# A change to a kernel

A Trainium2 kernel in raw Bass. Each change is traced through the code before it is run; then its result is given, and at the end why.

## The inputs

From the reference program:

~~~python
D_MODEL = 1024
BATCH = 1
SEQ = 512
DEPTH = 1
DEC_BATCH = 8
DEC_SEQ = 4
PAST_LEN = 2048
PAGE_SIZE = 128
SSM_WIDTH = D_MODEL // 2
SSM_GROUP = 16
SSM_GROUPS = SSM_WIDTH // SSM_GROUP
SSM_STATE = 64
NSA_HEADS = 8
HEAD_DIM = 64
NSA_WIDTH = NSA_HEADS * HEAD_DIM
NSA_KV = 2
NSA_REP = NSA_HEADS // NSA_KV
KV_WIDTH = NSA_KV * HEAD_DIM
BLK = 64
N_SEL = 16
WINDOW = 512
Q_CHUNK = 64
ROT_DIM = HEAD_DIM // 4
ROPE_THETA = 500000.0
MEM_LEN = 256
X_HEADS = 4
X_HEAD_DIM = 128
X_WIDTH = X_HEADS * X_HEAD_DIM
D_FF = 4 * D_MODEL
N_IN = SSM_WIDTH + NSA_WIDTH + 6 * KV_WIDTH + 3 * NSA_HEADS + 2 * D_MODEL
EPS = 1e-6
NEG_INF = -1e30
FORCE_SCORE = 1e4
F32 = jnp.float32
kernel_name = 'hybrid_s5_nsa_decode_step'
~~~

The reference program's inputs, by name, type and shape:

~~~text
x_prompt: float32 [1, 512, 1024]
x_sample: float32 [8, 4, 1024]
cache_nsa_kv: float32 [1, 160, 128, 4, 2, 64]
cache_win_kv: float32 [1, 8, 512, 2, 2, 64]
state_ssm: float32 [1, 8, 32, 64, 2]
cache_mem_kv: float32 [1, 8, 256, 2, 4, 128]
page_table: int32 [8, 16]
mem_prompt: float32 [1, 256, 1024]
g_mix_pre: float32 [1, 1024]
w_in: float32 [1, 1024, 3864]
ssm_lam_re: float32 [1, 32, 64]
ssm_lam_im: float32 [1, 32, 64]
ssm_log_dt: float32 [1, 32]
ssm_b_re: float32 [1, 32, 64, 16]
ssm_b_im: float32 [1, 32, 64, 16]
ssm_c_re: float32 [1, 32, 16, 64]
ssm_c_im: float32 [1, 32, 16, 64]
ssm_d: float32 [1, 512]
w_glu: float32 [1, 512, 512]
b_glu: float32 [1, 512]
cmp_pe_k: float32 [1, 64, 64]
w_cmpk1: float32 [1, 4096, 64]
w_cmpk2: float32 [1, 64, 64]
cmp_pe_v: float32 [1, 64, 64]
w_cmpv1: float32 [1, 4096, 64]
w_cmpv2: float32 [1, 64, 64]
w_br_ssm: float32 [1, 512, 1024]
w_br_nsa: float32 [1, 512, 1024]
w_out: float32 [1, 1024, 1024]
g_mix_post: float32 [1, 1024]
g_x_pre: float32 [1, 1024]
g_mem: float32 [1, 1024]
w_xq: float32 [1, 1024, 512]
w_xk: float32 [1, 1024, 512]
w_xv: float32 [1, 1024, 512]
w_xo: float32 [1, 512, 1024]
g_x_post: float32 [1, 1024]
g_mlp_pre: float32 [1, 1024]
w_up: float32 [1, 1024, 4096]
w_down: float32 [1, 4096, 1024]
g_mlp_post: float32 [1, 1024]
~~~

## The kernel

This version passes the check below. Parts that the changes do not touch are left out, as marked.

~~~python
import math
from contextlib import ExitStack
import numpy as np
import concourse.bass as bass
from concourse import mybir
F32 = mybir.dt.float32
F32R = mybir.dt.float32r
I32 = mybir.dt.int32
ALU = mybir.AluOpType
ACT = mybir.ActivationFunctionType
AX = mybir.AxisListType
P = 128
D = 1024
KD = D // P
TP, DB, DQ = 512, 8, 4
TS = DB * DQ
TOK = TP + TS
HALF = TOK // 2
NT = 5
PAST, PAGE = 2048, 128
PAGES = PAST // PAGE
# ... lines 22 to 28 left out
NH, HD, NKV, REP = 8, 64, 2, 4
BLK, NSEL = 64, 16
NBLK = PAST // BLK
WIN = 512
# ... lines 33 to 41 left out
NG2 = 2
# ... lines 43 to 75 left out
    for gg in range(NG2):
# ... lines 77 to 82 left out
    sp = np.zeros((TS, NG2, P))
    for gg in range(NG2):
# ... lines 85 to 91 left out
def hybrid_decoder_layer(nc, A, O):
# ... lines 93 to 97 left out
    with ctx:
        sems = {}
        def sem(name):
            if name not in sems:
                sems[name] = ctx.enter_context(nc.semaphore(name))
            return sems[name]
        ACOLS = 52904
# ... lines 105 to 107 left out
        with nc.sbuf_tensor("below_br", [P, BR_AT], F32):
            with nc.sbuf_tensor("rounded_br", [P, 4096], F32R) as rounded_br:
                with nc.sbuf_tensor("below_lo", [P, MN_LO - BR_AT - 4096], F32):
                    with nc.sbuf_tensor("rounded_lo", [P, 2048], F32R) as rounded_lo:
                        with nc.sbuf_tensor("below_hi", [P, MN_HI - MN_LO - 2048], F32):
                            with nc.sbuf_tensor("rounded_hi", [P, 2048], F32R) as rounded_hi:
# ... lines 114 to 120 left out
        def place(cols, at=None):
            if at is None:
                at = top[0]
                top[0] += cols
            assert at + cols <= ACOLS and not at < ZS < at + cols, (at, cols)
            return upper[:, at - ZS:at - ZS + cols] if at >= ZS else arena[:, at:at + cols]
# ... lines 127 to 133 left out
        br_hi, br_lo = (rounded_br[:, i * 2048:i * 2048 + 2048].rearrange("p (k t) -> p k t", k=8) for i in range(2))
        actT = place(KD * TOK).rearrange("p (k t) -> p k t", k=KD)
# ... lines 136 to 139 left out
        qT = place(REP * TOK).rearrange("p (r t) -> p r t", r=REP)
        kT = place(2 * TOK).rearrange("p (b t) -> p b t", b=2)
        gtk = place(NT * 24).rearrange("p (t c) -> p t c", t=NT)
        hz = place(2 * 2 * 68 * 2).rearrange("p (v g n h) -> p v g n h", v=2, g=2, n=68)
        kcT = place(272)
# ... lines 145 to 152 left out
        R = top[0]
        def C(name):
            o, n = _C[name]
            return consts[:, o:o + n]
        ident = C("ident")
# ... lines 158 to 162 left out
        psum = ctx.enter_context(nc.psum_tensor("banks", [P, 8, 512], F32))
        def bank(b, cols=512, at=0, rows=P):
            return psum[0:rows, b, at:at + cols]
# ... lines 166 to 170 left out
        eps = sm(1)
# ... lines 172 to 174 left out
        pv = sm(44)
# ... lines 176 to 208 left out
        h0raw = sm(256)
# ... lines 210 to 218 left out
        CU = 4
# ... lines 220 to 232 left out
        SP_PAGES = 9
# ... lines 234 to 245 left out
        kv_pg = place(4 * PAGES * 256, R + 9216).rearrange("p (k b n c) -> p k b n c", k=4, b=4, n=4)
        KV_AT = (0, 2, 1, 3)
# ... lines 248 to 250 left out
        imp = place(32, R + 2816)
        selm = place(32, R + 2848)
        pcs = place(32, R + 2880)
# ... lines 254 to 259 stand in the diff
        rk2 = place(900, R + 3900)
        so_sb = place(P, R + 9080)
        s_sel = place(PAST + TS, R + 5176)
# ... lines 263 to 272 stand in the diff
        gA = [[place(NA, att0 + m * NA) for m in range(KD)], [place(NA, R + 2048 + m * NA) for m in range(KD)]]
        gB = [[place(NB, att0 + at) for at in (2048, 2336, 2624, 3840, 4128, 4416, 4704, 2912)],
              [place(NB, at) for at in (att0 + 3200, att0 + 3488)] + [place(NB, R + 4096 + m * NB) for m in range(6)]]
        assert 3488 + NB <= 3840 and 4704 + NB <= 5 * D and KD * NA <= 2 * D
# ... lines 277 to 283 left out
        mn_hi, mn_lo = (a[:, :].rearrange("p (k t) -> p k t", k=KD) for a in (rounded_hi, rounded_lo))
# ... lines 285 to 395 left out
        index = {name: i for i, (name, _) in enumerate(chunks)}
        arrived, _n = [], [0] * RING
        for i, (_, parts) in enumerate(chunks):
# ... lines 399 to 437 left out
        def split_freed(n):
# ... lines 439 to 441 left out
            if kind == "gate":
                return sem("lin_done"), unit["gate", 15] + 1
# ... lines 444 to 488 left out
        def store(eng, dst, src):
            eng.dma_start(dst, src).then_inc(outs_done, 16)
# ... lines 491 to 501 left out
        once = {
            "tensor":
                "vecs_T lam_T h0_T c_T lags_mm lags_T z_mm hfin_T "
# ... lines 505 to 512 stand in the diff
            "gpsimd":
                "x_zeroed ones_set mhalf_set eps_set kc_zeroed zrow_set UM_padded w1a_zeroed w1b_zeroed qbd_zeroed qz_zeroed",
        }
        step_of = {n: (f"{e}_steps_done", i + 1) for e, names in once.items() for i, n in enumerate(names.split())}
        signalled = {}
        def step(name):
            return sem(step_of[name][0]), step_of[name][1]
        def signal(ins, name, n=1):
            if name in step_of:
                s, at = step_of[name]
                assert signalled.get(s, 0) == at - 1, (name, signalled)
                signalled[s] = at
                ins.then_inc(sem(s), 1)
            else:
                ins.then_inc(sem(name), n)
        class Own:
            def __init__(self, eng, name):
                self.eng, self.sem, self.n = eng, sem(name), 0
# ... lines 531 to 533 left out
            def wait(self):
                self.eng.wait_ge(self.sem, self.n)
# ... lines 536 to 540 left out
        def page_numbers(eng, first, n=8):
            return [eng.value_load(page_ids[0:1, bass.ds(first + i, 1)], min_val=0, max_val=NPOOL - 1)
                    for i in range(n)]
        def known_pages(eng, seqs, first, last):
            return {(q, p): eng.value_load(page_ids[0:1, q * PAGES + p:q * PAGES + p + 1], min_val=0, max_val=NPOOL - 1)
                    for q in seqs for p in range(first, last)}
        def raw_relaid(eng, j):
            for half in range(2):
                eng.wait_ge(sem(f"relaid_{half}"), j + 1)
        def raw_pages(eng, j, known, first, last, arrived):
            if j == 2 or j == 3:
                eng.wait_ge(*step("h_ready"))
            elif j in (0, 1, 6):
                eng.wait_ge(*freed(index[(("gate", 4), ("gate", 5), ("glu", 0))[(0, 1, 6).index(j)]]))
# ... lines 555 to 558 left out
            for p in range(first, last):
                page = known[q, p] if (q, p) in known else known_pages(eng, (q,), p, p + 1)[q, p]
# ... lines 561 to 563 left out
        def relay(eng, copy, j, half):
            u, k, slot = j // 4, j % 4, raw_slot(j)
            eng.wait_ge(sem(f"rows_in_{slot}"), 16 + 16 * SP_PAGES * raw_loads(j))
            eng.wait_ge(sem(f"more_rows_in_{slot}"), 16 * (PAGES - SP_PAGES) * raw_loads(j))
            if u:
# ... lines 569 to 574 stand in the diff
            if gg:
                eng.wait_ge(sem("page_values"), 4 * (gg - 1) + kc + 1)
            elif kc == 0:
                raw_relaid(eng, 13)
            else:
                eng.wait_ge(sem("cmp_done"), 2 * CU - (kc == 2))
            for b in range(4):
                q = gg * 4 + b
                for i in range(4):
                    p = kc * 4 + i
                    page = known[q, p] if (q, p) in known else known_pages(eng, (q,), p, p + 1)[q, p]
                    eng.dma_start(kv_pg[:, KV_AT[kc], b, i:i + 1, :],
                                  A["cache_nsa_kv"][0][bass.ds(page, 1), :, 2:4].rearrange("n p z g d -> p n (z g d)"))\
                        .then_inc(sem(f"kv_in_{kc}"), 16)
        block = ctx.enter_context(nc.Block())
        @block.sync
        def _(sp):
# ... lines 592 to 603 left out
            sp.dma_start(ident, A["consts"][:, 0:P]).then_inc(sem("ident_in"), 16)
# ... lines 605 to 614 left out
            sp.dma_start(x_a[0:TS, 4, :], A["x_sample"].rearrange("b q c -> (b q) c")).then_inc(sem("rows_in_4"), 16)
# ... lines 616 to 637 left out
            def store_gate(m):
                sp.wait_ge(sem("lin_out"), 2 * (unit[("gate", m)] + 1))
# ... lines 640 to 645 left out
            known = known_pages(sp, range(4), 0, SP_PAGES)
# ... lines 647 to 653 left out
            for n, j in enumerate(RAW_ORDER):
# ... lines 655 to 669 left out
                if j in (8, 9, 10):
                    known.update(known_pages(sp, (j - 3,), 0, SP_PAGES))
                if j in (10, 12):
                    sp.wait_ge(sem("cmp_done"), 3 + (j == 12))
# ... lines 674 to 687 stand in the diff
                    sp.wait_ge(sem("s_mm"), gg * 20 + b + 1)
                    sp.dma_start(keys_page(b, 4), w[0]).then_inc(sem(f"k_win_{b}"), 16)
# ... lines 690 to 693 left out
            sp.wait_ge(sem("snew_mm"), NG2)
            for t in range(2):
                sp.dma_start(memx[:, t, :], A["mem_prompt"][0, t * P:(t + 1) * P, :]).then_inc(sem("mem_in"), 16)
            sp.wait_ge(sem("nsa_s_out"), NG2)
# ... lines 698 to 708 left out
            def keys(b):
                if b >= 3:
                    sp.wait_ge(sem("kxs_T"), b - 2)
                sp.dma_start(kslots[b % 3], A["cache_mem_kv"][0, b, :, 0].rearrange("(t p) h d -> p t (h d)", p=P))\
                    .then_inc(sem(f"k_win_{b % 3}"), 16)
            def x_again(t):
                if t < 4:
                    sp.dma_start(x[:, t, :], A["x_prompt"][0, t * P:(t + 1) * P, :]).then_inc(sem("mem_in" if t < 2 else "x2_in"), 16)
                else:
                    sp.dma_start(x[0:TS, 4, :], A["x_sample"].rearrange("b q c -> (b q) c")).then_inc(sem("x2_in"), 16)
# ... lines 719 to 735 left out
            for b in range(DB):
                if b == 4:
                    sp.wait_ge(sem("kxs_T"), DB)
# ... lines 739 to 742 left out
            for t in range(NT):
# ... lines 744 to 746 left out
                else:
                    sp.dma_start(y_sample.rearrange("b q c -> (b q) c"), x[0:TS, 4, :]).then_inc(sem("y_stored"), 16)
            sp.wait_ge(sem("y_stored"), 16 * NT)
        @block.gpsimd
        def _(pool):
# ... lines 752 to 764 left out
            pool.wait_ge(sem("lin_out"), 2 * (unit[("in", 3)] + 1))
# ... lines 766 to 779 left out
            pool.dma_start(for_b[:, WIN - DQ:WIN, :], kvt[0:TS, 4, 512:768]).then_inc(sem("kv_stored"), 16)
# ... lines 781 to 786 left out
            known = known_pages(pool, range(4), SP_PAGES, PAGES)
# ... lines 788 to 791 left out
            for n, j in enumerate(RAW_ORDER):
                raw_pages(pool, j, known, SP_PAGES, PAGES, f"more_rows_in_{raw_slot(j)}")
                if n == 3:
                    pool.wait_ge(sem("y_mm"), 8)
                    zero_blocks(0, "w1a_zeroed")
                    pool.wait_ge(*step("ssm_states"))
                    store(pool, ssm_prompt[0, 0].rearrange("(g m) s z -> g (m s z)", m=2), hout[0:GP, 0:256])
# ... lines 799 to 812 stand in the diff
                    rms_n[0] += 1
                    n_rows = TS if squares[e][1] == 4 else P
# ... lines 815 to 822 left out
            pool.wait_ge(sem("sample_pv"), 4 * NG2)
# ... lines 824 to 847 left out
        def _(pe):
            own = Own(pe, "pe_steps")
# ... lines 850 to 861 stand in the diff
            def in_group(m, h):
                for k in range(KD):
                    ins = mm(bank(2 * m + h, (NA, NB)[h]), chunk(("in", 0), KD, 256)[:, k, m * P:(m + 1) * P],
                             actT[:, k, (HA, HB)[h]], start=(k == 0), stop=(k == KD - 1))
# ... lines 866 to 886 left out
            def back(m):
                M = P
                pe.wait_ge(sem("lin_out"), done_unit(("in", m)))
# ... lines 890 to 894 left out
                for t in range(NT):
                    n = tile_rows(t)
                    if m == 14:
                        ins = mm(bank(4 + 2 * (m % 2) + t // 4, 24, (t % 4) * P, rows=n), f[:, tok0(t):tok0(t) + n],
                                 quarters[:, 0:24], start=True, stop=True)
                        continue
# ... lines 901 to 910 stand in the diff
            in_group(1, 0)
            prenorm_T("mix", (4,))
# ... lines 913 to 915 left out
            for m in range(2, 15):
                c = chunk(("in", m // 2), KD, 256 if m < 14 else 24)
                if m == 14:
                    u = unit[("in", m)]
                    pe.wait_ge(sem("lin_out"), 2 * (u - 1))
# ... lines 921 to 972 left out
            pe.wait_ge(sem("lin_out"), done_unit(("gate", 6)))
# ... lines 974 to 982 left out
            pe.wait_ge(*step("q_roped"))
# ... lines 984 to 995 left out
            pe.wait_ge(*step("h_ready"))
            for q in range(4):
# ... lines 998 to 1000 left out
                if q == 3:
                    pe.wait_ge(sem("lin_out"), done_unit(("gate", 10)))
                    pe.wait_ge(*step("hfin_ready"))
# ... lines 1004 to 1019 left out
            pe.wait_ge(sem("lin_out"), done_unit(("gate", 11)))
# ... lines 1021 to 1031 left out
            pe.wait_ge(*step("ssm_states"))
# ... lines 1033 to 1039 left out
            def cmp1(u, d0, d1):
                v, first = u // 2, u % 2 == 0
                for d in range(d0, d1):
                    part = d // 32
                    if d % 32 == 0:
                        pe.wait_ge(sem(f"w1_in_{part}"), 32 * (v + 1))
                        pe.wait_ge(*step(("w1a_zeroed", "w1b_zeroed")[part]))
                        pe.wait_ge(sem(f"relaid_{part}"), 4 * u + 4)
                        if first:
                            pe.wait_ge(*step(("k_rows", "v_rows")[v]))
# ... lines 1050 to 1055 left out
            def cmp2(u):
# ... lines 1057 to 1065 left out
                else:
# ... lines 1067 to 1070 left out
                    if first:
                        pe.wait_ge(*step("v_copied"))
# ... lines 1073 to 1075 left out
            pe.wait_ge(sem("lin_out"), done_unit(("glu", 3)))
            for i in range(NPAIR + 3):
# ... lines 1078 to 1120 left out
                if i == NPAIR:
                    pe.wait_ge(sem("cmp_out"), CU)
                    pe.wait_ge(*step("pc_ready"))
                    for q in range(4):
                        ins = pe.transpose(bank(6, P, q * P, rows=64), pc_s[:, q * 64:(q + 1) * 64], ident)
                    signal(ins, "pc_T")
            pe.wait_ge(*step("blocks_ready"))
            pe.wait_ge(sem("o_taken"), NPAIR // 2)
            for q in range(4):
# ... lines 1130 to 1194 stand in the diff
                    elif n == 4:
                        pe.transpose(bank(b_, P, 0, rows=TS), s_sel[:, PAST:PAST + TS], ident)
                        ins = pe.transpose(bank(b_, P, P, rows=TS), s_win[:, WIN:WIN + TS], ident)
                    else:
# ... lines 1199 to 1232 stand in the diff
                n = split_at[name]
                pe.wait_ge(sem("w_lo"), n + 1)
                return (w[:, n % 2].rearrange("p (k c) -> p k c", k=KD) for w in (w_hi, w_lo))
            pe.wait_ge(*step("mn_lo"))
# ... lines 1237 to 1251 left out
            pe.wait_ge(*step("act_lo"))
            for m in (14, 15):
                u = unit["gate", m]
                pe.wait_ge(sem("lin_out"), 2 * (u - 1))
# ... lines 1256 to 1262 left out
            def branch(name, m, b):
# ... lines 1264 to 1270 left out
                if half == "A":
                    n, k0 = split_at[kind, m // 4], 4 * (kind == "bn")
                    pe.wait_ge(sem("w_lo"), n + 1)
                    pe.wait_ge(*step("br_lo"))
# ... lines 1275 to 1282 left out
            for v in range(BR0):
                if v in (0, 2):
                    pe.wait_ge(sem("lin_out"), 2 * (GATES - 1 + v // 2))
# ... lines 1286 to 1291 left out
            free["two"] = (sem("branch_out"), BR0)
# ... lines 1293 to 1352 left out
                claim("two", sem("c_lo"), q + 1)
# ... lines 1354 to 1357 left out
            def keys_T(b):
                pe.wait_ge(sem(f"k_win_{b % 3}"), 16 * NG2 + 16 * (b // 3 + 1))
                b0 = pair(("K", b), sem("kxsT_out"), b + 1)
# ... lines 1361 to 1364 left out
            def sample_scores(s_):
                b0 = late_bank(("SS", s_), sem("ss_out"), s_ + 1)
                pe.wait_ge(*step("qz_ready"))
                pe.wait_ge(sem("kxsT_out"), 4 * s_ + 4)
                for h in range(XH):
                    for j in range(4):
                        ins = mm(psum[j * 32:j * 32 + 32, b0, 0:256], qz[:, s_ * 4 + j, h, :], kxsT[j][:, h, :],
                                 start=(h == 0), stop=(h == XH - 1))
                signal(ins, "late_mm")
# ... lines 1374 to 1376 left out
                b0 = pair(("S", t), sem("px_exp"), 4 * i + 4)
# ... lines 1378 to 1383 left out
                claim("two", sem("pxT_out"), i + 1)
# ... lines 1385 to 1559 left out
        def _(act):
# ... lines 1561 to 1630 left out
            for n in range(8):
                ct, half = n // 2, n % 2
                act.wait_ge(sem("yT_T"), n + 1)
                if n == 0:
                    act.wait_ge(*step("ssm_states"))
# ... lines 1636 to 1642 left out
            def cmp_gelu(u):
# ... lines 1644 to 1648 left out
                if u >= 2:
                    act.wait_ge(sem("cmp2_mm"), u - 1)
# ... lines 1651 to 1660 left out
            for i in range(NPAIR + 2):
# ... lines 1662 to 1670 left out
                if i < NPAIR:
                    n = (PAIRS[i][0] + 1) * P
                    act.wait_ge(sem("mx_done"), i + 1)
                    if i == 0:
                        act.wait_ge(*step("ssm_read"))
                    for g in range(2):
                        at = 2 * i + g
                        signal(fn(p_sb[:, i % 2, g, 0:n], bank(2 * (i % 2) + g, n), ACT.Exp, bias=nmx[:, at:at + 1],
                                  accum_out=rsum[:, at:at + 1]), "p_ready")
                for j in RELAY_AT.get((1, i), ()):
                    relay(act, lambda o, a: fn(o, a, ACT.Copy), j, 1)
                if i == SC_AT + 2:
                    act.wait_ge(*step("pc_shifted"))
# ... lines 1684 to 1707 stand in the diff
                squares_n[0] += 1
                assert squares[e] == (kind, t)
# ... lines 1710 to 1720 left out
            act.wait_ge(sem("ps_T"), 6 * NG2)
            for t in range(2):
                square("mem", t, memx[:, t, :], memn[:, t, :], sem("mem_in"), 32)
            act.wait_ge(sem("nsa_s_out"), 2)
# ... lines 1725 to 1735 left out
            act.wait_ge(*step("act_lo"))
            act.wait_ge(*step("ssm_read"))
# ... lines 1738 to 1770 left out
            def y_square(i, t):
# ... lines 1772 to 1774 left out
                square(f"y{i}", t, psum[0:n, b0:b0 + 2, :].rearrange("p b c -> p (b c)"), xj, sem("post_T"), q + 1)
            def x_square(i, t):
                square(f"x{i}", t, x[0:tile_rows(t), t, :], xj, sem("x_new"), NT * i + TILES.index(t) + 1)
            def pre_hi(i, t):
                n = tile_rows(t)
                act.wait_ge(sem("pre_T"), NT * i + TILES.index(t) + 1)
# ... lines 1781 to 1793 left out
            def exp(t):
# ... lines 1795 to 1798 left out
                for h in range(XH):
                    signal(fn(px[:, i % 2, h, :], bank(b0 + h // 2, 256, (h % 2) * 256), ACT.Exp,
                              bias=xst[:, i * 8 + h:i * 8 + h + 1], accum_out=xst[:, i * 8 + 4 + h:i * 8 + 5 + h]), "px_exp")
# ... lines 1802 to 1896 left out
            act.wait_ge(*step("sp_max"))
# ... lines 1898 to 1950 left out
            for t in range(STEPS + 2):
                if t < STEPS:
                    if t < 16:
                        act.wait_ge(sem("hid_ready"), up_order.index(("upB", 2 * t + 1)) + 1)
# ... lines 1955 to 1969 left out
        def _(dve):
            own = Own(dve, "dve_steps")
            tt, ts, stt, cp = dve.tensor_tensor, dve.tensor_scalar, dve.scalar_tensor_tensor, dve.tensor_copy
            def link(ins):
                own(ins)
                own.wait()
# ... lines 1976 to 1984 left out
            def mark(name, *wait):
                own.wait()
                if wait:
                    dve.wait_ge(*wait)
                signal(dve.nop(), name)
# ... lines 1990 to 2182 left out
            for m in range(4, 15):
                dve.wait_ge(sem("back_T"), m - 3)
                M = 24 if m == 14 else P
# ... lines 2186 to 2261 left out
            def prompt_rows(v):
# ... lines 2263 to 2268 left out
                for part in range(2):
                    ds = slice(part * 32, part * 32 + 32)
# ... lines 2271 to 2280 left out
            for m in range(4):
                dve.wait_ge(sem("lin_out"), 2 * (unit[("glu", m)] + 1))
# ... lines 2283 to 2286 left out
            def cmp_take(u):
                dve.wait_ge(sem("cmp2_mm"), u + 1)
# ... lines 2289 to 2305 left out
            dve.wait_ge(*step("gtk_ready"))
# ... lines 2307 to 2330 left out
            for i in range(NPAIR + 3):
# ... lines 2332 to 2362 left out
                if i % 8 == 7 and i < NPAIR:
                    if i // 8 == 2:
                        dve.wait_ge(sem("hz_ready"), 3)
                        signal(cp(pe_rows.rearrange("p g (h n) -> p g h n", n=8),
                                  bc(hz[:, 0, :, 64:68, :].rearrange("p g n h -> p g (n h)").unsqueeze(2), [P, 2, NH, 8])), "v_copied")
                    cmp_take(i // 8)
                for j in RELAY_AT.get((0, i), ()):
# ... lines 2370 to 2375 stand in the diff
                    own(tt(v_bd.rearrange("p r (g d) -> p r g d", g=2),
                           bc(vcp[0:64].rearrange("p (g d) -> p g d", g=2).unsqueeze(1), [64, REP, 2, HD]),
                           bc(m3.unsqueeze(3), [64, REP, 2, HD]), ALU.mult))
                    dve.wait_ge(sem("pc_T"), 1)
                    own(cp(pcT, bank(6, rows=64)))
                    mark("blocks_ready")
            dve.wait_ge(sem("o_taken"), NPAIR // 2)
            for q in range(4):
                dve.wait_ge(sem("pv_done"), NPAIR + 1 + q)
# ... lines 2385 to 2405 stand in the diff
                dve.wait_ge(sem("imp_mm"), gg + 1)
                link(cp(imp, bank(6, 32, 64)))
# ... lines 2408 to 2413 left out
                link(tt(rk2, rk2, C("before"), ALU.mult))
                link(tt(rk, rk, rk2, ALU.add))
                own(dve.memset(selm, 0.0))
                link(dve.tensor_reduce(selm2, k1, AX.X, ALU.add))
# ... lines 2418 to 2440 stand in the diff
                    dve.wait_ge(sem("sel_exp"), 2 * gg + i + 1)
                    link(dve.reciprocal(c, c))
# ... lines 2443 to 2445 left out
                if gg:
                    dve.wait_ge(sem("sample_pv"), 4 * gg)
# ... lines 2448 to 2454 stand in the diff
                        own(cp(pT_sel[0:TS, 16, :], bank(b_, P, 0, rows=TS)))
                        signal(cp(pT_win[0:TS, 4, :], bank(b_, P, P, rows=TS)), "ps_out")
                    else:
                        signal(cp(pT_win[:, 0:4, :].rearrange("p n q -> p (n q)"), bank(b_)), "ps_out")
                dve.wait_ge(sem("sample_pv"), 4 * (gg + 1))
                signal(cp(so_sb, bank(7, P, 256)), "so_out")
                dve.wait_ge(sem("so_T"), gg + 1)
                for g in range(2):
                    s = slice(g * 64, g * 64 + 64)
                    src = psum[s, 7, 384:512].rearrange("p (b g q r) -> p g r b q", b=4, g=2, q=DQ)[:, g]
                    dst = nsaT[s, :, TP + gg * 16:TP + gg * 16 + 16].rearrange("p r (b q) -> p r b q", q=DQ)
                    ins = cp(dst, src)
# ... lines 2467 to 2472 stand in the diff
                return rstd2[0:P if kind == "mem" else tile_rows(t), e:e + 1]
            for t in range(2):
# ... lines 2475 to 2479 left out
            def act_lo(n):
# ... lines 2481 to 2547 left out
            dve.wait_ge(sem("lin_out"), 2 * GATES)
# ... lines 2549 to 2694 left out
            signal(dve.tensor_reduce(sst2[:, 0:2], ss, AX.X, ALU.max, negate=True), "sp_max")
# ... lines 2696 to 2777 left out
    arrays, A = {}, {}
# ... lines 2779 to 2781 left out
        A[name] = nc.dram_tensor(f"in_{name}", a.shape, mybir.dt.from_np(a.dtype), kind="ExternalInput").ap()
# ... lines 2783 to 2786 left out
~~~

## The check

Each version is built for the chip and then run in the instruction-level simulator with its race detector on. The run must end, and the outputs must be finite and agree with the reference within bounds. A version can fail by a data race, a semaphore race, a deadlock, NaN or inf, wrong values, a read of memory that it has not written, or a refusal by the build. The simulator fills memory that was never written with NaN and refuses most reads of bytes that still belong to an earlier tile.

## Change 1, to the kernel above

~~~diff
--- before.py
+++ after.py
@@ -254,6 +254,7 @@
         gs = place(6, R + 2912).rearrange("p (g j) -> p g j", g=2)
         gtmp = place(24, R + 2920)
         sst = place(16, R + 2944)
+        mx = sst[:, 6:11]
         selm2 = place(30, R + 2960)
         pT_sel = place(17 * P, R + 3000).rearrange("p (n q) -> p n q", q=P)
         rk = place(900, R + 3000)
@@ -263,10 +264,12 @@
         s_win = place(WIN + TS, R + 7256)
         KC_ORDER = (0, 2, 1, 3, 4)
         KT_BANKS = (0, 1, 4, 5)
+        PS_BANKS = (4, 5, 2, 3)
+        CS_BANK = (0, 6)
         def keys_page(b, kc):
             return kv_pg[:, KV_AT[kc % 4], b, :, 0:P]
-        qbd = place(256, R + 25920).rearrange("p (b c) -> p b c", b=DB)
-        assert R + 9216 + 4 * PAGES * 256 <= R + 25920 and R + 26176 <= ACOLS
+        qbd = h0raw.rearrange("p (b c) -> p b c", b=DB)
+        assert R + 9216 + 4 * PAGES * 256 <= R + 25920 <= ACOLS
         HA, HB = slice(0, TP // 2), slice(TP // 2, TOK)
         NA, NB = TP // 2, TOK - TP // 2
         x = place(NT * D, att0).rearrange("p (t c) -> p t c", t=NT)
@@ -505,8 +508,8 @@
                 "kx_T so2_T y2_sq",
             "vector":
                 "quarters_ready gains_ready half_angles lam_ready lam_out h0_out c_out bp_ready lags_ready roped "
-                "q_roped h_ready hfin_ready ssm_states k_rows ssm_read v_rows "
-                "pc_shifted pc_ready v_copied blocks_ready prompt_attn_done qbd_ready mn_lo act_lo br_lo qz_ready sp_max "
+                "q_roped h_ready hfin_ready ssm_states k_rows ssm_read v_rows qbd_ready "
+                "pc_shifted pc_ready v_copied blocks_ready prompt_attn_done mn_lo act_lo br_lo qz_ready sp_max "
                 "sp_ready y2_var",
             "scalar":
                 "dt_ready sines lgs_out gtk_ready z_out pc_exp mn_hi act_hi br_hi spT_out",
@@ -569,6 +572,23 @@
                 eng.wait_ge(sem("cmp_done"), 2 * u - 1 + half)
             src = raw_rows(j).rearrange("p n (g d) -> p (n g) d", g=2)[:, :, half * 32:half * 32 + 32]
             signal(copy(relaid[half][:, :, k * 32:k * 32 + 32], src.rearrange("p n d -> p d n")), f"relaid_{half}")
+        def sel_keys(eng, kc, known):
+            known.update({(4 + b, p): page for b in range(4)
+                          for (_, p), page in known_pages(eng, (4 + b,), kc * 4, kc * 4 + 4).items()})
+            eng.wait_ge(sem("s_mm"), 20 if kc == 0 else KC_ORDER.index(kc) * 4 + 4)
+            for b in range(4):
+                for i in range(4):
+                    eng.dma_start(kv_pg[:, KV_AT[kc], b, i:i + 1, 0:P],
+                                  A["cache_nsa_kv"][0][bass.ds(known[4 + b, kc * 4 + i], 1), :, 2].rearrange("n p g d -> p n (g d)"))\
+                        .then_inc(sem(f"kv_in_{kc}"), 16)
+        def sel_values(eng, kc, known):
+            eng.wait_ge(sem("page_values"), kc + 1)
+            eng.wait_ge(sem(f"kv_in_{kc}"), 16 * 16 * 2)
+            for b in range(4):
+                for i in range(4):
+                    eng.dma_start(kv_pg[:, KV_AT[kc], b, i:i + 1, P:256],
+                                  A["cache_nsa_kv"][0][bass.ds(known[4 + b, kc * 4 + i], 1), :, 3].rearrange("n p g d -> p n (g d)"))\
+                        .then_inc(sem(f"kv_in_{kc}"), 16)
         def sel_pages(eng, gg, kc, known):
             known.update({(gg * 4 + b, p): page for b in range(4)
                           for (_, p), page in known_pages(eng, (gg * 4 + b,), kc * 4, kc * 4 + 4).items()})
@@ -674,14 +694,18 @@
                     compress_weights(1, int(j == 12))
             win = A["cache_win_kv"][0]
             for gg in range(NG2):
-                sel_pages(sp, gg, 0, known)
                 if gg == 0:
+                    sel_pages(sp, gg, 0, known)
                     raw_relaid(sp, 4 * CU - 1)
                     weights(3)
-                sel_pages(sp, gg, 1, known)
                 if gg == 0:
+                    sel_pages(sp, gg, 1, known)
                     sp.wait_ge(*step("prompt_attn_done"))
                 else:
+                    for kc in (1, 0):
+                        sel_keys(sp, kc, known)
+                    for kc in (0, 1):
+                        sel_values(sp, kc, known)
                     weights(1)
                 for b in range(4):
                     w = win[gg * 4 + b].rearrange("(n p) z g d -> z p n (g d)", p=P)
@@ -799,14 +823,17 @@
                     store(pool, ssm_sample[0].rearrange("b (g m) s z -> (b g) (m s z)", m=2), hout[:, 256:512])
                     pool.wait_ge(sem("yT_T"), 8)
                     zero_blocks(1, "w1b_zeroed")
+                if n == 4:
+                    pool.wait_ge(*step("w1b_zeroed"))
+                    signal(pool.memset(qbd, 0.0), "qbd_zeroed")
                 if j in (8, 9):
                     known.update(known_pages(pool, (j - 2,), SP_PAGES, PAGES))
-            for gg in range(NG2):
-                sel_pages(pool, gg, 2, known)
-                if gg == 0:
-                    pool.wait_ge(sem("cmp2_mm"), CU)
-                    signal(pool.memset(qbd, 0.0), "qbd_zeroed")
-                sel_pages(pool, gg, 3, known)
+            sel_pages(pool, 0, 2, known)
+            sel_pages(pool, 0, 3, known)
+            for kc in (2, 3):
+                sel_keys(pool, kc, known)
+            for kc in (2, 3):
+                sel_values(pool, kc, known)
             def inverse_rms(n):
                 for _ in range(n):
                     e = rms_n[0]
@@ -850,12 +877,14 @@
             mm = pe.matmul
             def done_unit(name):
                 return 2 * (unit[name] + 1)
-            def linear(name, lhsT, rhs, K, M=P, last_of=None):
+            def linear(name, lhsT, rhs, K, M=P, within=None):
                 u = unit[name]
                 if u >= 2:
                     pe.wait_ge(sem("lin_out"), 2 * (u - 1))
                 b = 2 * (u % 2)
                 for k in range(K):
+                    if within and k == 2:
+                        within()
                     for h, toks in enumerate((HA, HB)):
                         ins = mm(bank(b + h, (NA, NB)[h], rows=M), lhsT(k), rhs[:, k, toks], start=(k == 0), stop=(k == K - 1))
                 signal(ins, "lin_done")
@@ -901,10 +930,10 @@
                     ins = pe.transpose(bank(4 + 2 * (m % 2) + t // 4, M, (t % 4) * P, rows=n),
                                        f[0:M, tok0(t):tok0(t) + n], ident[0:M, 0:M])
                 signal(ins, "back_T")
-            def gates(ms):
+            def gates(ms, within=None):
                 for m in ms:
                     c = chunk(("gate", m // 2), KD, 256)
-                    linear(("gate", m), lambda k: c[:, k, (m % 2) * P:(m % 2) * P + P], actT, KD)
+                    linear(("gate", m), lambda k: c[:, k, (m % 2) * P:(m % 2) * P + P], actT, KD, within=within)
             pe.wait_ge(sem("xT_out"), 2)
             in_group(0, 0)
             prenorm_T("mix", (2, 3))
@@ -1130,65 +1159,75 @@
                 for r in range(REP):
                     ins = mm(bank(4 + q, P, r * P), v_bd[:, r, :], pcT[:, q * P:(q + 1) * P], start=True, stop=True)
                 signal(ins, "pv_done")
+            def compressed_scores(gg):
+                pe.wait_ge(*step("gtk_ready"))
+                pe.wait_ge(*step("qbd_ready"))
+                mm(bank(CS_BANK[gg], 24), C("spread")[0:TS, gg * P:(gg + 1) * P], gtk[0:TS, 4, :], start=True, stop=True)
+                for b in range(4):
+                    ins = mm(psum[b * 32:b * 32 + 32, CS_BANK[gg], 32:64], qbd[:, gg * 4 + b, :],
+                             kcT[:, (gg * 4 + b) * 32:(gg * 4 + b) * 32 + 32], start=True, stop=True)
+                signal(ins, "sc_s_mm")
+            def importance(gg):
+                pe.wait_ge(sem("pc_s_ready"), gg + 1)
+                signal(mm(bank(6, 32, 64), C("rows4"), pcs, start=True, stop=True), "imp_mm")
+            def sample_keys_T(gg, u):
+                kc = KC_ORDER[u]
+                for b in range(4):
+                    U_ = gg * 20 + u * 4 + b
+                    if kc == 4:
+                        pe.wait_ge(sem(f"k_win_{b}"), 16 * (gg + 1))
+                    elif b == 0:
+                        pe.wait_ge(sem(f"kv_in_{kc}"), 16 * 16 * (gg + 1))
+                    if U_ >= 4:
+                        pe.wait_ge(sem("kt_out"), U_ - 3)
+                    for i in range(4):
+                        ins = pe.transpose(bank(KT_BANKS[b], P, i * P), keys_page(b, kc)[:, i, :], ident)
+                    signal(ins, "k_used")
+            def sample_scores(gg, u):
+                n4 = gg * 5 + u
+                pe.wait_ge(sem("kt_out"), 4 * n4 + 4)
+                if u == 0:
+                    pe.wait_ge(sem("lin_out"), done_unit(("gate", 4 * gg)))
+                if n4 >= 2:
+                    pe.wait_ge(sem("s_out"), n4 - 1)
+                for b in range(4):
+                    signal(mm(psum[b * 32:b * 32 + 32, 2 + n4 % 2, :], qbd[:, gg * 4 + b, :],
+                              keys_page(b, KC_ORDER[u]), start=True, stop=True), "s_mm")
+            compressed_scores(0)
             gates((0,))
             pe.wait_ge(*step("prompt_attn_done"))
+            importance(0)
             for gg in range(NG2):
                 if gg:
-                    pe.wait_ge(sem("nsa_s_out"), gg)
-                pe.wait_ge(*step("gtk_ready"))
-                signal(mm(bank(6, 24), C("spread")[0:TS, gg * P:(gg + 1) * P], gtk[0:TS, 4, :], start=True, stop=True),
-                       "gs_mm")
-                pe.wait_ge(*step("qbd_ready"))
-                for b in range(4):
-                    ins = mm(psum[b * 32:b * 32 + 32, 7, 0:32], qbd[:, gg * 4 + b, :],
-                             kcT[:, (gg * 4 + b) * 32:(gg * 4 + b) * 32 + 32], start=True, stop=True)
-                signal(ins, "sc_s_mm")
-                for u in range(5 + 1):
-                    if u < 5:
-                        kc = KC_ORDER[u]
-                        for b in range(4):
-                            U_ = gg * 20 + u * 4 + b
-                            if kc == 4:
-                                pe.wait_ge(sem(f"k_win_{b}"), 16 * (gg + 1))
-                            elif b == 0:
-                                pe.wait_ge(sem(f"kv_in_{kc}"), 16 * 16 * (gg + 1))
-                            if U_ >= 4:
-                                pe.wait_ge(sem("kt_out"), U_ - 3)
-                            for i in range(4):
-                                ins = pe.transpose(bank(KT_BANKS[b], P, i * P), keys_page(b, kc)[:, i, :], ident)
-                            signal(ins, "k_used")
-                    if u == 0:
-                        pe.wait_ge(sem("pc_s_ready"), gg + 1)
-                        signal(mm(bank(6, 32, 64), C("rows4"), pcs, start=True, stop=True), "imp_mm")
-                    if u >= 1:
-                        n4 = gg * 5 + u - 1
-                        pe.wait_ge(sem("kt_out"), 4 * n4 + 4)
-                        if n4 == 0:
-                            pe.wait_ge(sem("lin_out"), done_unit(("gate", 0)))
-                        if n4 >= 2:
-                            pe.wait_ge(sem("s_out"), n4 - 1)
-                        for b in range(4):
-                            signal(mm(psum[b * 32:b * 32 + 32, 2 + n4 % 2, :], qbd[:, gg * 4 + b, :],
-                                      keys_page(b, KC_ORDER[u - 1]), start=True, stop=True), "s_mm")
+                    pe.wait_ge(sem("lin_out"), done_unit(("gate", 3)))
+                sample_keys_T(gg, 0)
+                sample_keys_T(gg, 1)
+                sample_scores(gg, 0)
+                sample_keys_T(gg, 2)
+                sample_keys_T(gg, 3)
+                sample_scores(gg, 1)
+                sample_scores(gg, 2)
+                sample_keys_T(gg, 4)
+                sample_scores(gg, 3)
                 for br in range(2):
                     for b in range(4):
                         ins = mm(psum[b * 32:b * 32 + 32, 6, 128 + br * 32:160 + br * 32], qbd[:, gg * 4 + b, :],
                                  kT[:, br, TP:TOK], start=True, stop=True)
                 signal(ins, "snew_mm")
-                pe.wait_ge(sem("kt_out"), gg * 20 + 20)
-                pe.wait_ge(sem("s_out"), gg * 5 + 5)
+                sample_scores(gg, 4)
                 gates((1,) if gg == 0 else (5,))
                 pe.wait_ge(sem("pcg_ready"), gg + 1)
                 signal(pe.transpose(bank(7, P, 64, rows=32), pcs, ident), "pcs_T")
+                pe.wait_ge(sem("s_out"), gg * 5 + 5)
                 for n in range(6):
                     if n == 0:
                         pe.wait_ge(sem("p_sel"), gg + 1)
                     if n == 4:
                         pe.wait_ge(sem("p_win"), gg + 1)
                     q = gg * 6 + n
-                    if q >= 2:
-                        pe.wait_ge(sem("ps_out"), q - 1)
-                    b_ = 4 + q % 2
+                    if q >= 4:
+                        pe.wait_ge(sem("ps_out"), q - 3)
+                    b_ = PS_BANKS[q % 4]
                     if n < 4:
                         for i in range(4):
                             ins = pe.transpose(bank(b_, P, i * P), s_sel[:, (n * 4 + i) * P:(n * 4 + i + 1) * P], ident)
@@ -1199,34 +1238,43 @@
                         for i in range(4):
                             ins = pe.transpose(bank(b_, P, i * P), s_win[:, i * P:(i + 1) * P], ident)
                     signal(ins, "ps_T")
-                pe.wait_ge(sem("ps_out"), gg * 6 + 6)
                 pe.wait_ge(sem("v_win_in"), 64 * (gg + 1))
                 pe.wait_ge(sem("pcs_out"), gg + 1)
                 def pv(b, p, v, start=False, stop=False):
                     return mm(psum[b * 32:b * 32 + 32, 7, 256:384], p[:, b * 32:b * 32 + 32], v, start=start, stop=stop)
                 for b in range(4):
                     pv(b, pcT_s[0:32], vc[0:32, gg * 4 + b, :], start=True)
+                for i in range(PAGES):
+                    if i % 4 == 0:
+                        pe.wait_ge(sem("ps_out"), gg * 6 + i // 4 + 1)
+                        if gg:
+                            pe.wait_ge(sem(f"kv_in_{i // 4}"), 16 * 16 * 3)
+                    for b in range(4):
+                        ins = pv(b, pT_sel[:, i], kv_pg[:, KV_AT[i // 4], b, i % 4, P:256])
+                        if i % 4 == 3 and b == 3:
+                            signal(ins, "page_values")
+                pe.wait_ge(sem("ps_out"), gg * 6 + 6)
                 for b in range(4):
                     pv(b, pT_sel[0:TS, 16], kvt[0:TS, 4, 384:512])
                 for b in range(4):
                     pv(b, pT_win[0:TS, 4], kvt[0:TS, 4, 640:768])
-                for i in range(PAGES):
-                    for b in range(4):
-                        ins = pv(b, pT_sel[:, i], kv_pg[:, KV_AT[i // 4], b, i % 4, P:256])
-                        if i % 4 == 3 and b == 3:
-                            signal(ins, "page_values")
                 for i in range(WT):
                     for b in range(4):
                         ins = pv(b, pT_win[:, i], v_win[:, b, i, :], stop=(i == WT - 1))
                         if i == WT - 1:
                             signal(ins, "sample_pv")
-                pe.wait_ge(sem("so_out"), gg + 1)
-                signal(pe.transpose(bank(7, P, 384), so_sb, ident), "so_T")
+                def outputs_T():
+                    pe.wait_ge(sem("so_out"), gg + 1)
+                    signal(pe.transpose(bank(7, P, 384), so_sb, ident), "so_T")
                 if gg == 0:
-                    gates(range(2, 5))
-                    pe.wait_ge(sem("lin_out"), done_unit(("gate", 4)))
+                    gates((2,), outputs_T)
+                    compressed_scores(1)
+                    gates((3,))
+                    importance(1)
+                    gates((4,))
+                else:
+                    gates((12,), outputs_T)
             pe.wait_ge(sem("nsa_s_out"), 2)
-            gates((12,))
             prenorm_T("mem", range(2))
             gates((13,))
             def split_pair(name):
@@ -1684,24 +1732,31 @@
                     signal(fn(pc_s, pc_s, ACT.Exp), "pc_exp")
             def nsa_gate(m):
                 take(("gate", m), lambda h, ps, s: fn((gA, gB)[h][0][m], ps, ACT.Sigmoid))
+            def compressed_exp(gg):
+                act.wait_ge(sem("pcs_max"), gg + 1)
+                signal(fn(pcs, bank(CS_BANK[gg], 32, 32), ACT.Exp, bias=sst[:, 0:1], accum_out=sst[:, 1:2]), "pcs_exp")
+            compressed_exp(0)
             act.wait_ge(*step("prompt_attn_done"))
             act.wait_ge(sem("kv_stored"), 64)
+            own(fn(sst[:, 14:15], eps[:, 0:1], ACT.Sigmoid))
             nsa_gate(0)
             for gg in range(NG2):
-                act.wait_ge(sem("pcs_max"), gg + 1)
-                signal(fn(pcs, bank(7, 32), ACT.Exp, bias=sst[:, 0:1], accum_out=sst[:, 1:2]), "pcs_exp")
                 for u in range(20):
                     U_ = gg * 20 + u
                     act.wait_ge(sem("k_used"), U_ + 1)
                     b, kc = u % 4, KC_ORDER[u // 4]
                     signal(fn(keys_page(b, kc), bank(KT_BANKS[b]).rearrange("p (n k) -> p n k", n=4), ACT.Copy), "kt_out")
-                act.wait_ge(sem("sel_max"), gg + 1)
+                own(fn(sst[:, 15:16], eps[:, 0:1], ACT.Exp))
+                act.wait_ge(sem("sel_max"), 2 * gg + 1)
                 signal(fn(s_sel, s_sel, ACT.Exp, bias=sst[:, 2:3], accum_out=sst[:, 3:4]), "sel_exp")
+                act.wait_ge(sem("sel_max"), 2 * gg + 2)
                 signal(fn(s_win, s_win, ACT.Exp, bias=sst[:, 4:5], accum_out=sst[:, 5:6]), "sel_exp")
                 if gg == 0:
                     act.wait_ge(*step("qbd_ready"))
                 for m in (range(1, 5) if gg == 0 else (5,)):
                     nsa_gate(m)
+                    if m == 2:
+                        compressed_exp(1)
             squares_n = [0]
             def square(kind, t, src, junk_, *wait):
                 e = squares_n[0]
@@ -2370,6 +2425,13 @@
                     relay(dve, cp, j, 0)
                 if i == 9:
                     prompt_rows(1)
+                    dve.wait_ge(*step("qbd_zeroed"))
+                    for g in range(2):
+                        s = slice(g * 64, g * 64 + 64)
+                        for r in range(REP):
+                            own(cp(qbd[s].rearrange("p b (g q r) -> p b g q r", g=2, q=DQ)[:, :, g, :, r],
+                                   qT[s, r, TP:TOK].rearrange("p (b q) -> p b q", q=DQ)))
+                    mark("qbd_ready")
                 if i == NPAIR + 1:
                     dve.wait_ge(sem("p_T"), NPAIR)
                     m3 = C("vmask")[0:64].rearrange("p (r g) -> p r g", g=2)
@@ -2385,21 +2447,12 @@
                 dst = nsaT[:, :, q * P:(q + 1) * P]
                 own(tt(dst, dst, bank(4 + q).rearrange("p (r t) -> p r t", r=REP), ALU.add))
             mark("prompt_attn_done")
-            dve.wait_ge(*step("qbd_zeroed"))
-            for g in range(2):
-                s = slice(g * 64, g * 64 + 64)
-                for r in range(REP):
-                    own(cp(qbd[s].rearrange("p b (g q r) -> p b g q r", g=2, q=DQ)[:, :, g, :, r],
-                           qT[s, r, TP:TOK].rearrange("p (b q) -> p b q", q=DQ)))
-            own.wait()
-            mark("qbd_ready")
-            for gg in range(NG2):
-                dve.wait_ge(sem("gs_mm"), gg + 1)
-                link(tt(gtmp.rearrange("p (h j) -> p h j", j=3), bank(6, 24).rearrange("p (h j) -> p h j", j=3),
+            def select_blocks(gg):
+                dve.wait_ge(sem("sc_s_mm"), gg + 1)
+                link(tt(gtmp.rearrange("p (h j) -> p h j", j=3), bank(CS_BANK[gg], 24).rearrange("p (h j) -> p h j", j=3),
                         bc(C("hmask").unsqueeze(2), [P, NH, 3]), ALU.mult))
                 link(dve.tensor_reduce(gs[:, gg, :], gtmp.rearrange("p (h j) -> p j h", j=3), AX.X, ALU.add))
-                dve.wait_ge(sem("sc_s_mm"), gg + 1)
-                signal(dve.tensor_reduce(sst[:, 0:1], bank(7, 32), AX.X, ALU.max, negate=True), "pcs_max")
+                signal(dve.tensor_reduce(sst[:, 0:1], bank(CS_BANK[gg], 32, 32), AX.X, ALU.max, negate=True), "pcs_max")
                 dve.wait_ge(sem("pcs_exp"), gg + 1)
                 link(dve.reciprocal(sst[:, 1:2], sst[:, 1:2]))
                 signal(ts(pcs, pcs, sst[:, 1:2], None, ALU.mult), "pc_s_ready")
@@ -2418,23 +2471,31 @@
                 link(ts(selm[:, 1:31], selm2, NSEL - 3 - 0.5, NEG, ALU.is_gt, ALU.mult))
                 dve.wait_ge(sem("pc_s_ready"), gg + 1)
                 signal(ts(pcs, pcs, gs[:, gg, 0:1], None, ALU.mult), "pcg_ready")
+            def new_tokens(gg):
+                dve.wait_ge(sem("snew_mm"), gg + 1)
+                na = C("newadd")[:, gg * TS:(gg + 1) * TS]
+                own(tt(s_win[:, WIN:WIN + TS], bank(6, TS, 160), na, ALU.add))
+                link(tt(s_sel[:, PAST:PAST + TS], bank(6, TS, 128), na, ALU.add))
+                link(dve.tensor_reduce(mx[:, 4:5], s_sel[:, PAST:PAST + TS], AX.X, ALU.max))
+                signal(dve.tensor_reduce(sst[:, 2:3], mx, AX.X, ALU.max, negate=True), "sel_max")
+            select_blocks(0)
+            for gg in range(NG2):
                 for u, kc in enumerate(KC_ORDER):
+                    if kc == 4:
+                        new_tokens(gg)
                     dve.wait_ge(sem("s_mm"), gg * 20 + u * 4 + 4)
                     ps = bank(2 + (gg * 5 + u) % 2)
                     if kc < 4:
                         signal(tt(s_sel[:, kc * 512:(kc + 1) * 512].rearrange("p (n k) -> p n k", k=BLK),
                                   ps.rearrange("p (n k) -> p n k", k=BLK),
                                   bc(selm[:, kc * 8:kc * 8 + 8].unsqueeze(2), [P, 8, BLK]), ALU.add), "s_out")
+                        dve.wait_ge(sem("s_out"), gg * 5 + u + 1)
+                        own(dve.tensor_reduce(mx[:, kc:kc + 1], s_sel[:, kc * 512:(kc + 1) * 512], AX.X, ALU.max))
                     else:
                         own(tt(s_win[:, 0:DQ], ps[:, 0:DQ], C("winadd"), ALU.add))
                         signal(cp(s_win[:, DQ:WIN], ps[:, DQ:WIN]), "s_out")
-                dve.wait_ge(sem("snew_mm"), gg + 1)
-                na = C("newadd")[:, gg * TS:(gg + 1) * TS]
-                own(tt(s_sel[:, PAST:PAST + TS], bank(6, TS, 128), na, ALU.add))
-                own(tt(s_win[:, WIN:WIN + TS], bank(6, TS, 160), na, ALU.add))
                 dve.wait_ge(sem("s_out"), gg * 5 + 5)
                 own.wait()
-                own(dve.tensor_reduce(sst[:, 2:3], s_sel, AX.X, ALU.max, negate=True))
                 signal(dve.tensor_reduce(sst[:, 4:5], s_win, AX.X, ALU.max, negate=True), "sel_max")
                 for i, (tile, name) in enumerate(((s_sel, "p_sel"), (s_win, "p_win"))):
                     c = sst[:, 3 + 2 * i:4 + 2 * i]
@@ -2448,7 +2509,7 @@
                 signal(cp(pcT_s[0:32, :], bank(7, P, 64, rows=32)), "pcs_out")
                 for n in range(6):
                     dve.wait_ge(sem("ps_T"), gg * 6 + n + 1)
-                    b_ = 4 + (gg * 6 + n) % 2
+                    b_ = PS_BANKS[(gg * 6 + n) % 4]
                     if n < 4:
                         signal(cp(pT_sel[:, n * 4:n * 4 + 4, :].rearrange("p n q -> p (n q)"), bank(b_)), "ps_out")
                     elif n == 4:
@@ -2467,6 +2528,8 @@
                     if g == 0:
                         own(ins)
                 signal(ins, "nsa_s_out")
+                if gg == 0:
+                    select_blocks(1)
             def inverse_rms(kind, t):
                 e = square_at[(kind, t)]
                 dve.wait_ge(sem("inverse_rms"), e + 1)
~~~

### Trace

1. Hunks in order.
 - `mx = sst[:, 6:11]`: a view of five of sst's 16 columns.
 - `PS_BANKS = (4, 5, 2, 3)`, `CS_BANK = (0, 6)`; qbd moves onto `h0raw` (256 columns).
 - `qbd_ready` moves to just after `v_rows` in the vector list.
 - `sel_keys`/`sel_values` split the gg=1 page loads: semaphores `kv_in_*`, `s_mm`, `page_values`; buffer kv_pg.
 - sync uses the split for kc 1, 0; gpsimd for kc 2, 3, and zeroes qbd at n == 4.
 - `linear`/`gates` gain `within`.
 - tensor: compressed scores, importance, key transposes and scores are reordered; gate 12 moves ahead of the `nsa_s_out` wait.
 - scalar: `compressed_exp`, two table warmers in sst columns 14 and 15, `sel_max` now counts two per gg.
 - vector: qbd filled at i == 9, `select_blocks`, `new_tokens`, running maxima in mx.

2. qbd on h0raw. Width is 8·32 = 256, matching `sm(256)`. One old reader of h0raw is the transpose behind `h0_T`. The memset follows gpsimd's wait on `ssm_states` at n == 3, after `h0_out` in vector's list, so those reads are over. Step counts: `w1a_zeroed w1b_zeroed qbd_zeroed` are signalled at n = 3, 3, 4, which matches the list. Other views of h0raw would be in omitted lines.

3. Can vector stall for ever at i == 9 on `qbd_zeroed`? Gpsimd needs `y_mm`, `ssm_states` and `yT_T`, which precede the prompt loop, and the fifth raw load. The raw waits that show are on `h_ready` and freed chunks of gates and glu 0, all earlier; lines 555-558 are left out. Vector's order is `v_rows` (from `prompt_rows(1)`) and then `qbd_ready`, matching the list. No cycle shows.

4. Earlier `qbd_ready` also implied that kcT was complete. What orders kcT now? `compressed_scores(0)` comes after `pe.wait_ge(*step("blocks_ready"))`, marked at i == NPAIR+1 after `own.wait()`, later than the `cmp_take` calls. Closed.

5. Units and banks. The in units are 0..14, gates 6..11 and glu 0..3 take 15..24, so gate 0 is unit 25: banks 2, 3. Gate 1 uses 0, 1; gate 2 uses 2, 3; gate 3 uses 0, 1; gate 4 uses 2, 3; gate 5 uses 0, 1; gate 12 uses 2, 3. That parity agrees with the old gate 0 wait ahead of the score in bank 2.

6. Bank 0 for `compressed_scores(0)`: glu 3 (unit 24, banks 0, 1) was awaited before the prompt loop, and the prompt scores were consumed through the `o_taken` and `blocks_ready` waits. Gate 0 touches 2, 3. Vector reads bank 0, signals `pcs_max`, scalar then reads it. The next writer of bank 0 is `sample_keys_T(0, 0)`, after `importance(0)` has waited for `pc_s_ready` 1. No collision. Each of the four score matmuls has start=True and accumulates nothing, so clearing written-bits loses nothing: the Trainium skill's PSUM page says start clears bits and not data.

7. Bank 6. importance(0) follows `prompt_attn_done`. snew follows `sample_scores(gg, 3)`, which waits s_out gg·5+2, signalled after vector's read of imp. `compressed_scores(1)` follows outputs_T's wait on `so_out` 1, after `new_tokens(0)` has read bank 6. importance(1) waits `pc_s_ready` 2, after both readers. Closed.

8. Key order at gg=0. U = 0..3 need no kt_out; U = 4..7 wait 1..4. Score u=0 waits kt_out 4 and writes bank 2; u=1 bank 3; u=2 bank 2 with s_out 1. The window transposes U = 16..19 wait k_win 16, whose load waits s_mm 1..4 from score 0, already issued. Score 4 waits kt_out 20, s_out 3. At gg=1 n4 = 5 takes bank 3, after gate 4 is out; keys in banks 0, 1 follow gate 3's evacuation. Vector uses `2 + (gg * 5 + u) % 2`, the same bank.

9. PS banks. gg=0: 4, 5, 2, 3, 4, 5; q=4 waits ps_out 1. gg=1: q=6 takes bank 2, q=8 bank 4, q=11 bank 3 with ps_out 8. Before them `s_out` gg·5+5 frees banks 2, 3 and kt_out 20 or 40 frees 4, 5. Gates 2 and 12, in banks 2, 3, come after the ps_out 6 or 12 waits.

10. Loads at gg=1. kv_in_kc stands at 256 after gg=0. Keys add 256, giving 512, which `sample_keys_T` awaits. Values are issued only after `16 * 16 * 2`, and end at 768, awaited before that page group's products. So no value completion can fill a key wait. Key overwrites wait s_mm 20, 12, 8, 16 for kc 0, 1, 2, 3: each last score on that slot, kc 4 included for slot 0. Values wait page_values kc+1, signalled in order 0..3. At gg=1 the window keys wait s_mm 21..24.

11. Does gpsimd's removed `cmp2_mm` wait guard kc 3? It preceded the qbd memset at the old address. kc 3 still waits cmp_done 2·CU, as kc 1 does on sync, but its region's earlier tenants are in lines left out. Unresolved, with no printed overlap.

12. Gate 12 before nsa_s_out: `outputs_T` runs inside it and feeds `nsa_s_out` 2, so its weights must arrive without that signal. Sync issues weights(3) and weights(1) before the late waits: four chunks, and gate chunks 0, 1, 2, 6 are four, glu having been consumed earlier. The transposition writes bank 7 while the gate accumulates in 2, 3; `gg` in the closure is the current one. No deadlock shows.

13. Maxima. mx[:, kc] is written after `s_out`; mx[:, 4] by link, whose wait covers all previous own steps. The reduce over five columns then gives `sel_max` 2gg+1, with all of s_sel written. Scalar's in-place exp overlaps only s_win work on vector. The s_win reduce follows `s_out` gg·5+5 and `own.wait()`, giving 2gg+2. Columns 0..5, 6..10, 14, 15 do not overlap.

14. select_blocks(1) writes rk and rk2 over pT_sel. Vector has already waited `sample_pv` 4, after every product of gg=0. Its `pcs_exp` 2 comes from scalar after gate 2; gate 2 needs so_out. Gate 3 waits for unit 26 out, importance(1) for vector: no cycle. `own` on scalar would be defined in lines left out.

15. Forecast: every traced wait closes. The riskiest new access is the early bank 0 score, closed by `pc_s_ready` before the key transposes. What remains is omitted aliasing around h0raw and kc 3. A pass is expected; a data race would be the likeliest failure.

Verdict before the run: it passes the check (chance of passing: 77 in 100).

### Result

The version passed the check.

## Why change 1 passed

A near version failed with a data race:

~~~text
RaceCondition: Serialization hazard (Pool instruction with Q7 core 0 writing SBUF partitions 64-79 then Pool instruction with Q7 core 4 writing SBUF partitions 64-79): the earlier instruction is Pool instruction #78 and engine Pool is only synchronized with Pool instructions through #14 when the current instruction issues; two Q7 cores both reading, or both writing, the same 16 SBUF partitions at the same time can corrupt data and hang the Pool engine (seen on trn2 hardware). Make the Pool engine wait for the earlier instruction's completion before it issues the current one.
Earlier instruction:
[cut]
~~~

From that version to this one (the hunks that bear on the fault; 7 others are left out):

~~~diff
--- before.py
+++ after.py
@@ -823,4 +825,5 @@
                     zero_blocks(1, "w1b_zeroed")
                 if n == 4:
+                    pool.wait_ge(*step("w1b_zeroed"))
                     signal(pool.memset(qbd, 0.0), "qbd_zeroed")
                 if j in (8, 9):
~~~

The place most easily broken is the qbd memset that Pool now issues at `n == 4`, soon after `zero_blocks(1, "w1b_zeroed")` at `n == 3`. Consecutive Pool instructions do not hold the Q7 cores to one order. The passing version puts `pool.wait_ge(*step("w1b_zeroed"))` directly before `signal(pool.memset(qbd, 0.0), "qbd_zeroed")`.

The near version lacks that wait. Its message reports two unordered Pool writes to partitions 64-79, by Q7 core 0 and then core 4. Cores are counted from the operand's start partition, so the first operand likely starts at 64 and the second at 0. The printed part of the message names neither buffer; the likely pair is a block zeroed by `zero_blocks` and the 128-partition qbd memset. They need not share bytes: the same 16 partitions are enough. That rule comes from the message; the Trainium skill's GPSIMD page adds that program order is no barrier between cores.

Before the change, `pool.wait_ge(sem("cmp2_mm"), CU)` ahead of the memset protected it, since PE's `cmp1` waits for `w1b_zeroed`. Moving the memset dropped that protection. Seven other hunks between the two versions are not printed, and the near run says nothing about the bank and `kv_in` edits of the change.

On a chip. No chip run of this version is shown, and a pass in the simulator leaves that open.

The trace in hindsight. The forecast was right, but without the real risk: no step asked whether two Pool memsets were ordered. Step 2 counted "n = 3, 3, 4" for the signals and passed over the new wait beside the memset. Step 11 asked what the removed `cmp2_mm` wait guarded, yet looked only at kc 3.

The recounted kv_in values 256, 512 and 768, the s_mm waits 20, 12, 8, 16 and the PS_BANKS sequence agree with the code.

Steps 3, 5, 11, 12 and 14 lean on left-out lines or on a guess; step 12 supposes how many chunks `weights` issues. For the simulator, the pass settles the doubts over kc 3 and h0raw aliasing.

To carry over. When a Pool memset is moved away from a wait, check that another wait or an explicit drain still orders it after every earlier Pool compute instruction that writes some of the same 16 partitions from a different start partition, even if the buffers do not overlap.
